# A change to a kernel

A Trainium2 kernel in raw Bass. Each change is traced through the code before it is run; then its result is given, and at the end why.

## The inputs

From the reference program:

~~~python
D_MODEL = 1024
BATCH = 1
SEQ = 512
DEPTH = 1
CTX_LEN = 256
GRID_W = 64
CONV_DIM = D_MODEL
CONV_K = 31
SSM_EXPAND = 2
SSM_INNER = SSM_EXPAND * D_MODEL
SSM_HEAD_DIM = 64
SSM_HEADS = SSM_INNER // SSM_HEAD_DIM
SSM_GROUPS = 8
SSM_HPG = SSM_HEADS // SSM_GROUPS
SSM_STATE = 128
SSM_CONV_K = 5
SSM_CHUNK = 128
SSM_GN = SSM_GROUPS * SSM_STATE
XBC_DIM = SSM_INNER + 2 * SSM_GN
D_FF = 4 * D_MODEL
N_BRANCH = 2
COL_XBC = 0
COL_DT = COL_XBC + XBC_DIM
COL_Z = COL_DT + 2 * SSM_HEADS
COL_GLU = COL_Z + SSM_INNER
COL_GATE = COL_GLU + 2 * CONV_DIM
PROJ_DIM = COL_GATE + N_BRANCH * D_MODEL
EPS = 1e-6
F32 = jnp.float32
_first_inputs = first_inputs
_narrow_inputs = first_inputs
HEAD_DIM = 64
RWKV_HEADS = 8
RWKV_WIDTH = RWKV_HEADS * HEAD_DIM
ATT_Q_HEADS = 8
ATT_KV_HEADS = 2
ATT_GROUP = ATT_Q_HEADS // ATT_KV_HEADS
ATT_WIDTH = ATT_Q_HEADS * HEAD_DIM
KV_WIDTH = ATT_KV_HEADS * HEAD_DIM
WINDOW = 128
BLOCK = 128
DECAY_LORA = 32
ICLR_LORA = 32
GATE_LORA = 96
def setup_inputs(seed=0):
    out = dict(first_inputs(seed))
    for name, value in second_inputs(seed + 1).items():
        if name != "x":
            out[name + "_2"] = value
    for name, value in third_inputs(seed + 2).items():
        if name != "x":
            out[name + "_3"] = value
    return out
def setup_inputs(seed=0):
    import zlib
    import numpy as np
    out = dict(_drawn_inputs(seed))
    spreads = {}
    factors = {'ssm_d': 8.0,
     'gm_ln_g_3': 25.981,
     'gm_ln_b_3': 28.152,
     'gm_b_s_3': 26.518,
     'fox_b_f_3': 48.616,
     'final_norm_g_3': 21.494,
     'ffn_norm_g_3': 3.256,
     'fox_w_o_3': 13.679,
     'ffn_conv_b_3': 3.16,
     'fox_w_qkvf_3': 4.993}
    for name, (base, spread) in spreads.items():
        noise = np.random.default_rng([zlib.crc32(name.encode()), seed]).standard_normal(out[name].shape)
        drawn = base * np.exp(spread * noise) if base else spread * noise
        out[name] = __import__('jax').numpy.asarray(drawn.astype(out[name].dtype))
    for name, factor in factors.items():
        out[name] = (out[name] * factor).astype(out[name].dtype)
    return out
~~~

## The kernel

This version passes the check below. Parts that the changes do not touch are left out, as marked.

~~~python
import math
from contextlib import ExitStack, contextmanager
import concourse.bass as bass
from concourse import mybir
F32 = mybir.dt.float32
F32R = mybir.dt.float32r
ALU = mybir.AluOpType
ACT = mybir.ActivationFunctionType
AX = mybir.AxisListType
P = 128
D = 1024
DB = D // P
T = 512
TC = 256
EPS = 1e-6
RING = 4
# ... lines 17 to 19 left out
        self.eng, self.sem, self.n = eng, sem, 0
        self.at = None
    def tick(self, ins):
        ins.then_inc(self.sem, 1)
        self.n += 1
        return self.n
# ... lines 26 to 34 left out
    def loop(self, iters, per):
        base = self.n
        with self.eng.Fori(0, iters) as i:
            self.at = (i, base, per)
            yield i
            assert self.n - base == per, (self.n - base, per)
        self.at = None
        self.n = base + per * iters
class Stage:
# ... lines 44 to 47 left out
    def sb_twice(self, name, shape):
        with self.nc.sbuf_tensor(f"{self.name}_{name}", shape, F32) as whole:
# ... lines 50 to 53 left out
    def sem(self, name):
        self.sems.append(self.nc.alloc_semaphore(f"{self.name}_{name}"))
        return self.sems[-1]
# ... lines 57 to 62 left out
        self.rows, self.first, self.loads = 0, {}, []
    def add(self, name, *pieces):
        n = pieces[0][1].shape[0]
        self.first[name] = self.rows
# ... lines 67 to 81 left out
def allocate_core(nc, ctx, ins):
    core = Core()
    core.nc, core.ins = nc, ins
    sb = lambda name, shape: ctx.enter_context(nc.sbuf_tensor(name, shape, F32))
    core.ident = sb("ident", [P, P])
    core.mean_of_width = sb("mean_of_width", [P, P])
    core.mean_of_head = sb("mean_of_head", [P, P])
    core.eps = sb("eps", [P, 1])
    core.resid = sb("resid", [P, DB, T])
    par = core.par = Params()
# ... lines 92 to 119 left out
    core.columns = sb("columns", [P, par.tiles * P])
    core.mod = sb("mod", [P, 6 * DB, 2])
    core.cond = sb("cond", [P, DB, 2])
    core.eps2 = sb("eps_squared", [P, 1])[:]
    core.small, core.small_used = sb("small", [P, T]), 0
    core.few = lambda n, rows=P: few_columns(core, n, rows)
    arena = core.arena = Arena(nc, "arena", ARENA)
    core.xs, core.normed, core.ssm_gate = arena.f(XS_AT, XB), arena.f(TOKENS_AT, DB), arena.f(SSM_GATE_AT, DB)
    flat = arena.f(FLATS_AT, ATT_AT - FLATS_AT).rearrange("p b t -> p (b t)")
    wide = 3 * RWB * (T + 1)
    core.shifted = flat[:, 0:wide].rearrange("p (b t) -> p b t", b=3 * RWB)
    core.lora = flat[:, wide:wide + 2 * (T + 1)].rearrange("p (b t) -> p b t", b=2)
    left = wide + 2 * (T + 1)
    core.masks = {"joins": flat[:, left:left + (1 + len(LEVELS)) * P].rearrange("p (n t) -> p n t", t=P)}
    left += (1 + len(LEVELS)) * P
    for name in ("first_join", "upper", "upto"):
        core.masks[name] = flat[:, left:left + P]
        left += P
    core.masks["window"] = arena.f(WINDOW_AT, 2).rearrange("p b (c t) -> p (b c) t", t=2 * P)
    core.att = arena.f(ATT_AT, RWB + 2)
    core.r7 = {n: arena.f(SECOND_AT + k * RWB, RWB) for k, n in enumerate(("lw", "en", "bonus", "g", "eg", "a", "kk", "kn"))}
# ... lines 141 to 145 left out
def column(core, name, k=0, n=1):
    first = core.par.first[name]
# ... lines 148 to 151 left out
SSM_HEADS = SSM_GROUPS * SSM_HPG
SSM_INNER = SSM_HEADS * SSM_P
XB = SSM_INNER // P
BB = SSM_GROUPS
CH = T // P
# ... lines 157 to 161 left out
CONV_K, SHORT_K = 31, 5
# ... lines 163 to 167 left out
def ssd_stage(core, cum_dram, xs, bc_dram, cxb_dram, dt, dta, normed, ssm_gate):
    nc, w_in = core.nc, core.ins["w_in"][0]
    st = Stage(nc, "ssd")
    H, G, R, N = SSM_HEADS, SSM_GROUPS, SSM_HPG, SSM_N
    W = R * SSM_P
    GB = W // P
# ... lines 174 to 181 left out
    over = sb("exp_chunk", [P, CH, 2 * H])
# ... lines 183 to 193 left out
    state = sb("state", [P, 2, CH, W])
# ... lines 195 to 199 left out
    ones, after, before = mix[:, 4, 0, :], mix[:, 4, 1, :], mix[:, 4, 2, :]
# ... lines 201 to 216 left out
    y_done, ys, y_turned, outs = st.sem("y_products"), st.sem("y_sums"), st.sem("y_turned"), st.sem("group_out")
# ... lines 218 to 224 left out
    with nc.Block() as block:
# ... lines 226 to 288 left out
        def _(pe):
# ... lines 290 to 317 left out
            pe.sem_inc(y_done, 8)
            pe.sem_inc(cb_done, 1)
            with pe.Fori(0, G) as g:
# ... lines 321 to 366 left out
                for c in range(CH):
# ... lines 368 to 372 left out
                    ins.then_inc(y_done, 1)
# ... lines 374 to 377 left out
                    ins.then_inc(y_done, 1)
# ... lines 379 to 386 left out
        def _(act):
# ... lines 388 to 397 left out
            with act.Fori(0, G) as g:
                act.wait_ge(weighted, g * 6 + 6)
                for k, out in enumerate((x_tm[:, 0:2, :], x_tm[:, 2:4, :], b_tm[:], xc_tm[:], bc_tm[:])):
                    act.wait_ge(turned, g * 5 + (5 + k + 1))
                    out = out.rearrange("p c w -> p (c w)")
                    act.activation(out, turn[k % 2][:, 0:out.shape[-1]], ACT.Copy).then_inc(taken, 1)
# ... lines 404 to 417 left out
                act.activation(at(ssm_gate, g), side_banks[0][:, :].unsqueeze(1), ACT.Sigmoid).then_inc(side_emptied, 1)
        @block.vector
        def _(dve):
# ... lines 421 to 433 left out
            for half in range(2):
                rows = slice(64 * half, 64 * half + 64)
# ... lines 436 to 438 left out
            with order.loop(G, 2 * (CH - 1) + 2 * CH + GB + 4) as g:
                dve.wait_ge(cb_done, g + 2)
                view = cb_bank[:, :].rearrange("p (c t) -> p c t", c=CH)
# ... lines 442 to 449 left out
                dve.tensor_copy(state[:, 1, CH - 1, :], state_bank[:, W:2 * W]).then_inc(states, 1)
                for j in range(CH - 1):
                    dve.wait_ge(states, g * 4 + (j + 1))
                    for d in range(2):
                        c = j if d == 0 else CH - 1 - j
                        decay = heads(over, c, c + 1, d, g)
                        mark = order.tick(dve.tensor_tensor(off[:, d:d + 1, :].rearrange("p c (r x) -> p c r x", r=R),
                                          state[:, d, c:c + 1, :].rearrange("p c (r x) -> p c r x", r=R), decay, ALU.mult))
                    dve.wait_ge(state_done, g * 4 + (j + 2))
                    order.wait(mark)
                    dve.tensor_tensor(state[:, 0, j + 1, :], off[:, 0, :], state_bank[:, 0:W], ALU.add)
                    dve.tensor_tensor(state[:, 1, CH - 2 - j, :], off[:, 1, :], state_bank[:, W:2 * W], ALU.add).then_inc(states, 1)
                for c in range(CH):
                    dve.wait_ge(y_done, g * 8 + (8 + 2 * c + 1))
# ... lines 464 to 469 left out
                    mark = order.tick(dve.tensor_tensor(y_tm[:, c, :], off[:, 0, :], off[:, 1, :], ALU.add))
                    dve.wait_ge(y_done, g * 8 + (8 + 2 * c + 2))
                    order.wait(mark)
                    dve.tensor_tensor(y_tm[:, c, :], y_tm[:, c, :], diag_banks[c % 2][:, 0:W], ALU.add).then_inc(ys, 1)
                dve.wait_ge(y_turned, g + 1)
                for b in range(GB):
                    x_b = at(xs, g * GB + b)
                    y_b = turn[b][:, :].unsqueeze(1)
                    mark = order.tick(dve.scalar_tensor_tensor(x_b, x_b, skip[:, bass.ds(g * GB + b, 1)], y_b, ALU.mult, ALU.add))
                dve.wait_ge(side_emptied, g * 3 + (3 + GB))
                order.wait(mark)
# ... lines 481 to 484 left out
def first_block(core, scratch):
    nc, ins, arena = core.nc, core.ins, core.arena
    flat = lambda n: arena.f(Front.DT_AT + 2 * n, 2).rearrange("p b t -> p (b t)")[0:2 * SSM_HEADS, 0:T + TC]
    dt, dta = flat(0), flat(1)
    front_blocks(core, ins["x"][0], ins["ctx"][0], scratch, dt, dta)
    with nc.sbuf_tensor("arena_first", [P, Front.RING_AT, T], F32, align_bytes=SLOT):
# ... lines 491 to 493 left out
HEAD = 64
RW = 512
RWB = RW // P
# ... lines 497 to 501 left out
KVW = 128
COL_GATE2 = COL_ATT + RW + 2 * KVW
GN_EPS = 64e-5
QH, KVH, NEG = 8, 2, -1e30
LEVELS = (2, 4, 8, 16, 32)
NH = RW // HEAD
GB2 = 2 * DB
def build_masks(core, order, masks, place):
    pool = order.eng
    rows = lambda half: slice(64 * half, 64 * half + 64)
    window, joins, first_join, upper, upto = (masks[n] for n in ("window", "joins", "first_join", "upper", "upto"))
    same, full = [place[:, 0, n * P:(n + 1) * P] for n in range(2)], place[:, 0, 2 * P:3 * P]
# ... lines 514 to 516 left out
    mark = order.tick(pool.affine_select(out=window[:, 1:CH, 0:P], in_=window[:, 1:CH, 0:P], compare_op=ALU.is_gt, fill=NEG,
                                         base=0, pattern=[[0, CH - 1], [1, P]], channel_multiplier=-1))
    order.wait(mark)
    order.then(pool.affine_select(out=window[:, :, P:2 * P], in_=window[:, :, P:2 * P], compare_op=ALU.is_ge, fill=NEG,
                                  base=0, pattern=[[0, CH], [-1, P]], channel_multiplier=1))
    order.then(pool.affine_select(out=full, in_=full, compare_op=ALU.is_ge, fill=0.0, base=0, pattern=[[1, P]], channel_multiplier=-1))
    order.then(pool.tensor_copy(same[0], core.ident[:]))
    order.then(pool.memset(upto, 0.0))
    for half in range(2):
        order.then(pool.tensor_copy(upto[rows(half), rows(half)], full[rows(half), rows(half)]))
    order.then(pool.tensor_tensor(upper, upto, core.ident[:], ALU.subtract))
    for n in range(1 + len(LEVELS)):
        m = 2 << n
        now, before = same[(n + 1) % 2], same[n % 2]
        order.then(pool.memset(now, 1.0))
        grid = now.rearrange("p (b t) -> p b t", t=m)
        order.then(pool.affine_select(out=grid, in_=grid, compare_op=ALU.is_ge, fill=0.0, base=0, pattern=[[-m, P // m], [0, m]], channel_multiplier=1))
        order.then(pool.affine_select(out=grid, in_=grid, compare_op=ALU.is_ge, fill=0.0, base=m - 1, pattern=[[m, P // m], [0, m]], channel_multiplier=-1))
# ... lines 535 to 538 left out
    order.then(pool.tensor_tensor(first_join, first_join, joins[:, 0, :], ALU.subtract))
def branch_stage(core):
    nc, ins = core.nc, core.ins
    st = Stage(nc, "branch")
    r7, masks = core.r7, core.masks
    y, y_att = r7["lw"], r7["en"]
    NH2 = NH // 2
    shifted, att, arena = core.shifted, core.att, core.arena
    flat = lambda ap: ap.rearrange("p b t -> p (b t)")
# ... lines 548 to 554 stand in the diff
    pt = [arena.f(place + 9 + n, 1)[:, 0, :].rearrange("p (n t) -> p n t", n=4) for n in range(2)]
    w1 = [arena.f(place + 11 + n, 1)[:, 0, :].rearrange("p (h t) -> p h t", h=NH2) for n in range(2)]
    state = [arena.f(place + 13 + n, 1)[:, 0, :].rearrange("p (b t) -> p b t", b=RWB) for n in range(2)]
    sinks = core.few(QH)
# ... lines 559 to 566 stand in the diff
    k_place = shifted[:, RWB:2 * RWB, 1:T + 1].rearrange("p (x n) (h t) -> p x n h t", x=2, h=NH2)
    rb_t, rk_t = k_place[:, 0, :, :, :], k_place[:, 1, :, :, :]
    eg = r7["eg"]
    inv = eg.rearrange("p (x n) (h t) -> p x n h t", x=2, h=NH2)
    x_c = ab_t[:, 0, :, :].rearrange("p h t -> p (h t)")
    u_c = ab_t[:, 1, :, :].rearrange("p h t -> p (h t)")
    banks = st.banks(8)
    w1_bank, t_bank, spare = banks[0:2], banks[2:4], banks[4]
    score_bank, pt_bank, o_bank = banks[5], banks[6], banks[7]
    sem = st.sem
# ... lines 577 to 589 stand in the diff
    NP = 10
    N1 = 2 * len(LEVELS)
    NT = 2 + 2 * N1 - 2
    fill_bank = lambda n: (w1_bank + t_bank)[n % 4]
    wide = lambda m, n=NH2: m.unsqueeze(1).to_broadcast([P, n, P])
    heads = lambda bank: bank[:, :].rearrange("p (h t) -> p h t", h=NH2)
    def added(n, half, turned_too):
        return 2 + 4 * n + (2 if turned_too else 0) + half + 1 - (2 if n == len(LEVELS) - 1 else 0)
    with nc.Block() as block:
        @block.sync
        def _(sp):
            sp.dma_start(sinks, ins["attn_sinks_2"].to_broadcast([P, QH])).then_inc(sinks_in, 16)
        @block.gpsimd
        def _(pool):
            order = Order(pool, p_order)
            order.tick(pool.memset(kd[:, :, 0:P], 0.0))
            order.tick(pool.memset(v_tm_att[:, 0:1, :], 0.0))
            for buf in (q_z, over):
                mark = order.tick(pool.memset(buf, 0.0))
            order.wait(mark)
            for half in range(2):
                ends = eg[rows(half), :, :].rearrange("p b (c t) -> p b c t", t=HEAD)[:, :, :, HEAD - 1:HEAD]
                order.then(pool.tensor_copy(over[rows(half), :, :, half:half + 1], ends))
            pool.sem_inc(pre_over, 1)
            pool.sem_inc(pre_pool, 1)
            pool.sem_inc(prods, NP)
            pool.sem_inc(scored, 4)
            pool.sem_inc(pv_done, 4)
            pool.sem_inc(x_done, 2)
# ... lines 619 to 642 stand in the diff
                    pool.tensor_tensor(joined_ab[:, n, :, :, :].rearrange("p x h t -> p (x h) t"), ab_t.rearrange("p x h t -> p (x h) t"),
                                       wide(joins[:, n + 1, :], NH), ALU.mult).then_inc(joined, 1)
        @block.tensor
        def _(pe):
            for t in range(CH):
                ins_ = pe.transpose(banks[5][:, t * P:(t + 1) * P], att[:, RWB + 1, t * P:(t + 1) * P], core.ident[:])
            ins_.then_inc(pre_pe, 1)
            for j in range(KVH):
                for half in range(2):
                    ins_ = pe.matmul(banks[6 + j][rows(half), :], core.ident[:, HEAD * j:HEAD * (j + 1)], att[:, RWB, :], start=True, stop=True)
                ins_.then_inc(pre_pe, 1)
            pe.wait_ge(pre_copy, 3)
            pe.wait_ge(pre_pool, 1)
            def scores(i, hp):
                pe.wait_ge(q_staged, i * 2 + 2)
# ... lines 658 to 664 stand in the diff
                for n in range(4):
                    ins_ = pe.transpose(pt_bank[:, n * P:(n + 1) * P], s[hp % 2][:, n // 2, n % 2 * P:(n % 2 + 1) * P], core.ident[:])
# ... lines 667 to 715 stand in the diff
                    for x in range(2):
                        pe.wait_ge(t_added, i * NT + (x + 1 if n == 0 else added(n - 1, x, False)))
                        if n == 0:
                            pe.wait_ge(masked, i * NP + NP)
                        for h in range(NH2):
                            ins_ = pe.matmul(w1_bank[x][:, h * P:(h + 1) * P], joined_ab[:, n, x, h, :], inv[:, 0, x, h, :], start=True, stop=True)
                        ins_.then_inc(w1_done, 1)
                    last = n == len(LEVELS) - 1
                    for x in range(2):
# ... lines 725 to 728 left out
                        for h in range(NH2):
                            ins_ = pe.matmul(w1_bank[x][:, h * P:(h + 1) * P], inv[:, 1, x, h, :], w1[x][:, h, :], start=True, stop=True)
                        ins_.then_inc(t_done, 1)
                    for x in range(2):
                        if last:
                            pe.wait_ge(t_added, i * NT + added(n - 1, x, True))
                        for h in range(NH2):
                            ins_ = pe.matmul(t_bank[x][:, h * P:(h + 1) * P], w1[x][:, h, :], inv[:, 1, x, h, :], start=True, stop=True)
                        ins_.then_inc(t_done, 1)
                    if n >= 1:
                        weighted_sum(i, n - 1)
                    if n <= 2:
                        scores(i, n + 1)
                def stay_busy(count):
                    for n in range(count):
                        pe.matmul(t_bank[1][:, n % 4 * P:(n % 4 + 1) * P], core.ident[:], core.resid[:, n % DB, 0:P], start=True, stop=True)
# ... lines 745 to 754 stand in the diff
                        stay_busy(7)
                    pe.wait_ge(s_ready, i * 2 + (par + 1))
                    for b in range(RWB):
                        ins_ = pe.matmul(w1_bank[0][p, b * P:(b + 1) * P], a_i[:, b, p], now[:, b, :], start=False, stop=b == RWB - 1)
                    ins_.then_inc(x_done, 1)
                    for b in range(RWB):
                        pe.matmul(spare[:, b * P + 64 * par:b * P + 64 * par + 64], now[:, b, :], r_i[:, b, p], start=False, stop=False)
                    pe.wait_ge(x_copied, i * 2 + (par + 1))
                    if par == 0:
# ... lines 764 to 770 stand in the diff
                    pe.wait_ge(u_copied, i * 2 + (par + 1))
                    for b in range(RWB):
                        f = slice(b * P, (b + 1) * P)
                        pe.matmul(t_bank[0][:, f], b_tm[p, f], u_c[p, f], start=True, stop=False)
                        ins_ = pe.matmul(t_bank[0][:, f], k_tm[p, f], v_tm[p, f], start=False, stop=True)
# ... lines 776 to 782 stand in the diff
            act.wait_ge(pre_pe, 1)
            act.activation(v_tm_att[:, 1:1 + CH, :], banks[5][:, :].rearrange("p (c t) -> p c t", c=CH), ACT.Copy).then_inc(pre_copy, 1)
            for j in range(KVH):
                act.wait_ge(pre_pe, 2 + j)
# ... lines 787 to 793 stand in the diff
                for n in range(len(LEVELS)):
                    for x in range(2):
                        act.wait_ge(w1_done, i * N1 + (N1 + 2 * n + x + 1))
                        act.activation(w1[x], heads(w1_bank[x]), ACT.Copy).then_inc(w1_copied, 1)
                    if n <= 3:
                        act.wait_ge(top_ready, i * 4 + (n + 1))
                        buf = n % 2
                        for half in range(2):
                            act.activation(s[buf][:, half, :], s[buf][:, half, :], ACT.Exp, bias=top[buf][:, half:half + 1],
                                           accum_out=den[buf][:, half:half + 1]).then_inc(exps, 1)
                        act.activation(sink_e[buf], sink_e[buf], ACT.Exp).then_inc(exps, 1)
                    if n >= 1:
# ... lines 806 to 812 stand in the diff
                    act.activation(x_c[p, :], w1_bank[0][p, :], ACT.Copy).then_inc(x_copied, 1)
# ... lines 814 to 825 stand in the diff
            dve.wait_ge(pre_over, 1)
            dve.sem_inc(s_masked, 1)
            dve.sem_inc(s_ready, 1)
            def softmax_top(i, hp):
# ... lines 830 to 836 stand in the diff
                order.then(dve.tensor_tensor(top[buf], top[buf], sinks[:, h:h + 2], ALU.min))
                dve.tensor_tensor(sink_e[buf], top[buf], sinks[:, h:h + 2], ALU.subtract).then_inc(top_ready, 1)
            def softmax_end(i, hp):
                buf = hp % 2
                dve.wait_ge(exps, i * 12 + (3 * hp + 3))
# ... lines 842 to 851 stand in the diff
                for x in range(2):
                    pair(2 + x, inv[:, 0, x, :, :], first_join)
                dve.wait_ge(masked, i * NP + 4)
                for x in range(2):
                    order.tick(dve.tensor_tensor(inv[:, 1, x, :, :], ab_t[:, x, :, :], wide(joins[:, 0, :]), ALU.mult))
                order.wait(order.n)
                for x in range(2):
                    order.tick(dve.tensor_tensor(inv[:, 1, x, :, :], inv[:, 1, x, :, :], wide(core.ident[:]), ALU.add))
                order.wait(order.n)
                for x in range(2):
                    dve.tensor_tensor(inv[:, 0, x, :, :], inv[:, 0, x, :, :], wide(core.ident[:]), ALU.add).then_inc(t_added, 1)
                for n, (dst, m) in enumerate(((ak_t, upper), (rb_t, upto), (rk_t, upto))):
                    for x in range(2):
                        pair(4 + 2 * n + x, dst[:, x, :, :], m[:])
                softmax_top(i, 0)
                for n in range(len(LEVELS)):
                    last = n == len(LEVELS) - 1
                    for which, bank in ((1, t_bank),) if last else ((0, w1_bank), (1, t_bank)):
                        for x in range(2):
                            done = 4 * n + (0 if last else 2 * which) + x + 1
                            dve.wait_ge(t_done, i * (NT - 2) + done)
                            dst = inv[:, which, x, :, :]
                            dve.tensor_tensor(dst, dst, heads(bank[x]), ALU.add).then_inc(t_added, 1)
                    if n <= 3:
                        softmax_end(i, n)
                    if n <= 2:
                        softmax_top(i, n + 1)
                for par in range(2):
# ... lines 880 to 886 stand in the diff
    st.close()
E3 = 2 * D
EB3 = E3 // P
GROUPS3, GDIM = 8, 256
LN_EPS = 1e-5
F3 = 2 * D
FB3 = F3 // P
FH = 16
NEG3 = -1e30
FIRST_AT, RING_AT, WORK_AT, SECOND_AT, EXTRA_AT, NORMED_AT, ARENA = 0, 32, 44, 50, 72, 82, 98
XS_AT, TOKENS_AT, SSM_GATE_AT = 0, 16, 24
FLATS_AT, ATT_AT, WINDOW_AT, LORA_AT = 0, 17, 23, 25
class Arena:
    def __init__(self, nc, name, blocks):
        self.nc, self.name, self.blocks, self.pieces = nc, name, blocks, 0
    def piece(self, first, n, dtype):
        assert first + n <= self.blocks
        self.pieces += 1
        with ExitStack() as ctx:
            if first:
                ctx.enter_context(self.nc.sbuf_tensor(f"{self.name}_before{self.pieces}", [P, first, T], F32, align_bytes=SLOT))
            held = ctx.enter_context(self.nc.sbuf_tensor(f"{self.name}{self.pieces}", [P, n, T], dtype, align_bytes=SLOT))
        return held[:]
    def f(self, first, n):
        return self.piece(first, n, F32)
# ... lines 912 to 924 left out
class Flow:
    AHEAD = 2
    def __init__(self, st, arena, first, banks, jobs):
        per = STEP_COLS // T
        flat = lambda ap: ap.rearrange("p b t -> p (b t)")
# ... lines 930 to 962 left out
    def load(self, sp, jobs, first=0, end=None):
        for j in jobs:
            for s in range(first, end or j.steps):
# ... lines 966 to 969 left out
                kb, k0 = j.cuts[part], j.first_row[part]
                src = j.w.rearrange("(k p) n -> p k n", p=P)[:, k0:k0 + kb, group * j.cols:(group + 1) * j.cols]
                dst = self.raw[g % RING][:, 0:kb * j.cols].rearrange("p (k n) -> p k n", k=kb)
                sp.dma_start(dst, src).then_inc(self.landed[g % RING], 16)
    def split_high(self, act, q):
# ... lines 975 to 980 left out
        kb, cols = self.shape(g)
        act.activation(self.high[q % self.AHEAD][:, 0:kb * cols], self.raw[g % RING][:, 0:kb * cols], ACT.Copy).then_inc(self.high_done, 1)
    def split_low(self, dve, q):
# ... lines 984 to 987 left out
        kb, cols = self.shape(g)
        dve.tensor_tensor(self.low[g % RING][:, 0:kb * cols], self.raw[g % RING][:, 0:kb * cols],
                          self.high[q % self.AHEAD][:, 0:kb * cols].bitcast(F32), ALU.subtract).then_inc(self.low_done, 1)
    def bank(self, j, n):
        return self.banks[(j.bank0 + n) % len(self.banks)][0:j.m, 0:j.cols if j.tokens else j.widths[n % j.units]]
    def multiply(self, pe, j, after=None):
# ... lines 994 to 1025 left out
        self.core, self.arena, self.st = core, core.arena, Stage(core.nc, name)
# ... lines 1027 to 1034 left out
class Front:
    DT_AT, RING_AT, HIGH_AT, LOW_AT, CONTEXT_AT, PAD_AT, BC_AT, EV_AT, COND_AT, CXB_AT, PROD_AT = 32, 36, 48, 56, 64, 72, 84, 88, 89, 90, 94
# ... lines 1037 to 1040 left out
    def __init__(self, core, x, ctx_in, u_dram, bc_dram, cxb_dram):
        self.core, self.x, self.ctx_in, self.u_dram, self.bc_dram, self.cxb_dram = core, x, ctx_in, u_dram, bc_dram, cxb_dram
        nc, arena, ins = core.nc, core.arena, core.ins
        st = self.st = Stage(nc, "front")
        sem = st.sem
        flat = lambda ap: ap.rearrange("p b t -> p (b t)")
# ... lines 1047 to 1062 left out
        self.one, self.a_exp = core.few(1, 2 * SSM_HEADS), core.few(1, 2 * SSM_HEADS)
        self.banks = st.banks(8)
        self.ada_banks, self.mod_bank = self.banks[5:7], self.banks[7]
        self.zeroed, self.constants, self.params_in = sem("zeroed"), sem("constants"), sem("params_in")
# ... lines 1067 to 1084 left out
        one = lambda w, by, ready=None: Work(w, [lat], (DB,), P, by=by, ready=ready)
        two = lambda w, n: Work(w, [lat, con], (DB,), P, by="dve", ready=None if n else con_ready, ready_at=1, widths=(T, TC))
# ... lines 1087 to 1106 left out
    def sync(self, sp):
# ... lines 1108 to 1112 left out
        for b in range(DB):
            if b in self.POOL_B:
                sp.wait_ge(self.pool_conv, (self.POOL_B.index(b) + 1) * (CONV_K - 1))
            else:
                sp.wait_ge(self.v_conv, [c for pair in self.DVE_PAIRS for c in pair].index(b) + 1)
# ... lines 1118 to 1120 left out
        core = self.core
# ... lines 1122 to 1128 left out
        for half in range(2):
# ... lines 1130 to 1136 left out
        for half in self.halves:
            pool.memset(half, 0.0).then_inc(self.padded, 1)
        order = Order(pool, self.pool_conv)
# ... lines 1140 to 1147 left out
        core, flow, units = self.core, self.flow, self.units
        tiles = core.par.tiles
# ... lines 1150 to 1227 left out
        core, flow, units, par = self.core, self.flow, self.units, self.core.par
        order = Order(act, self.a_order)
        act.wait_ge(self.zeroed, 1)
        for tile, row, n, col, ap in par.loads:
# ... lines 1232 to 1256 left out
        context, taps, before = 0, 0, None
# ... lines 1258 to 1314 left out
        core = self.core
# ... lines 1316 to 1335 left out
        core, flow, order = self.core, self.flow, Order(act, self.dt_parts)
# ... lines 1337 to 1341 left out
        order.n = 0
        flow.wait_emptied(act, j, 1)
        order.then(act.activation(self.dta, self.dt, ACT.Abs, bias=column(core, "ssm_dt_bias")[0:H2, :]))
        order.then(act.activation(self.dta, self.dta, ACT.Exp, scale=-1.0))
# ... lines 1346 to 1348 left out
        core, flow, units = self.core, self.flow, self.units
        order = self.order = Order(dve, self.v_order)
        tiles = core.par.tiles
# ... lines 1352 to 1372 left out
        both = lambda name, k, n: column(core, name, k, n).unsqueeze(2).to_broadcast([P, n, 2])
# ... lines 1374 to 1418 left out
        core, flow, order = self.core, self.flow, self.order
        out, out_c = self.places(n)
        rows = [(out, 0, T, self.centered)] + ([(out_c, 1, TC, self.centered_c)] if out_c is not None else [])
# ... lines 1422 to 1440 left out
        core, order = self.core, self.order
# ... lines 1442 to 1485 left out
    def __init__(self, rg, name, weight, from_done, whole=False, before=None):
        self.rg, self.core, self.weight, self.from_done, self.whole, self.before = rg, rg.core, weight, from_done, whole, before
        sem = lambda what: rg.st.sem(f"{name}_{what}")
        self.high_done, self.low_done, self.squared, self.added = sem("high"), sem("low"), sem("squared"), sem("added")
        self.summed, self.rooted, self.ready = sem("summed"), sem("rooted"), sem("factor")
        self.per = 2 if before else 1
        self.sums = self.per * (DB - 1) + (1 if before else 0)
# ... lines 1493 to 1535 left out
    def root(self, act, bank, n=1, eps=None):
        act.wait_ge(self.summed, n)
        act.activation(self.rg.rms, bank[:, :], ACT.Sqrt, bias=eps or self.core.eps[:]).then_inc(self.rooted, 1)
    def root_of_tokens(self, act, bank, n, eps=None):
# ... lines 1540 to 1550 left out
        self.rg, sem = rg, lambda what: rg.st.sem(f"{name}_{what}")
        arena = rg.arena
        self.whole, self.low, self.high = arena.f(FIRST_AT, F2B), arena.r(FIRST_AT, F2B), arena.r(SECOND_AT, F2B)
        self.silu_done, self.high_done, self.low_done, self.resid_done = sem("silu"), sem("hidden_high"), sem("hidden_low"), sem("resid")
        self.order = sem("vector_order")
# ... lines 1556 to 1568 left out
        before = self.into.before
# ... lines 1570 to 1579 left out
        before = self.into.before
# ... lines 1581 to 1600 left out
        order = Order(dve, self.order)
# ... lines 1602 to 1837 left out
class ConvFfn:
    RAW, TAPS = 4, 3
# ... lines 1840 to 1966 left out
    def rows(self, half):
        return slice(self.DH * half, self.DH * half + self.DH)
# ... lines 1969 to 2961 left out
~~~

## The check

Each version is built for the chip and then run in the instruction-level simulator with its race detector on. The run must end, and the outputs must be finite and agree with the reference within bounds. A version can fail by a data race, a semaphore race, a deadlock, NaN or inf, wrong values, a read of memory that it has not written, or a refusal by the build. The simulator fills memory that was never written with NaN and refuses most reads of bytes that still belong to an earlier tile.

## Change 1, to the kernel above

~~~diff
--- before.py
+++ after.py
@@ -548,7 +548,6 @@
     place = NORMED_AT
     kd = flat(arena.f(place, 3))[:, 0:KVH * (P + T)].rearrange("p (h t) -> p h t", h=KVH)
     v_tm_att = flat(arena.f(place + 3, 2))[:, 0:(1 + CH) * KVW].rearrange("p (c w) -> p c w", c=1 + CH)
-    v_i = flat(arena.f(place + 3, 2))[:, (1 + CH) * KVW:(3 + CH) * KVW].rearrange("p (c w) -> p c w", c=2)
     window, joins, first_join, upper, upto = (masks[n] for n in ("window", "joins", "first_join", "upper", "upto"))
     q_z = arena.f(place + 5, 2).rearrange("p x (b t) -> p x b t", b=RWB)
     s = [arena.f(place + 7 + n, 1)[:, 0, :].rearrange("p (h k) -> p h k", h=2) for n in range(2)]
@@ -559,8 +558,6 @@
     top, den, sink_e = ([core.few(2) for n in range(2)] for what in range(3))
     over = core.few(RWB * 2 * CH * 2).rearrange("p (b c x) -> p b c x", b=RWB, c=2 * CH)
     place = LORA_AT
-    a_i, r_i, w_i = (arena.f(place + n, 1)[:, 0, :].rearrange("p (b t) -> p b t", b=RWB) for n in range(3))
-    b_z, k_z = (arena.f(place + 3 + 2 * n, 2).rearrange("p x (b t) -> p x b t", b=RWB) for n in range(2))
     b_tm, k_tm, v_tm = (arena.f(place + 7 + n, 1)[:, 0, :] for n in range(3))
     ab_t, ak_t = (arena.f(place + 10 + 2 * n, 2).rearrange("p x (h t) -> p x h t", h=NH2) for n in range(2))
     joined_ab = arena.f(place + 14, 2 * len(LEVELS)).rearrange("p (n x) (h t) -> p n x h t", x=2, h=NH2)
@@ -577,13 +574,12 @@
     v_order, p_order = sem("vector_order"), sem("pool_order")
     sinks_in, pre_pool, zeroed, pre_pe = sem("sinks_in"), sem("constants"), sem("zeroed"), sem("kv_products")
     pre_copy, pre_over = sem("kv_copied"), sem("state_decay_ready")
-    b_staged, a_staged, r_staged = sem("b_k_v_staged"), sem("a_staged"), sem("r_staged")
     turned, token_major = sem("factors_turned"), sem("factors_token_major")
     prods, masked, joined = sem("pair_products"), sem("pair_masked"), sem("joins_masked")
     w1_done, w1_copied, t_done, t_added = sem("join_products"), sem("join_copied"), sem("inverse_products"), sem("inverse_added")
     x_done, x_copied, u_done, u_copied = sem("rhs_products"), sem("rhs_copied"), sem("u_products"), sem("u_copied")
     s_done, s_ready, y_done, y_copied = sem("state_products"), sem("state_ready"), sem("y_products"), sem("y_copied")
-    q_staged, v_staged, scored, s_masked, top_ready = sem("q_staged"), sem("v_staged"), sem("scores_done"), sem("scores_masked"), sem("score_max_ready")
+    q_staged, scored, s_masked, top_ready = sem("q_staged"), sem("scores_done"), sem("scores_masked"), sem("score_max_ready")
     exps, probs, p_turned, p_copied = sem("exps"), sem("probs_ready"), sem("probs_turned_done"), sem("probs_copied")
     pv_done, o_copied, held = sem("pv_products"), sem("attention_copied"), sem("products_held")
     rows = lambda par: slice(64 * par, 64 * par + 64)
@@ -619,24 +615,11 @@
             pool.sem_inc(y_done, 1)
             pool.sem_inc(w1_done, N1)
             pool.wait_ge(pre_copy, 3)
-            pool.wait_ge(zeroed, 3)
-            with pool.Fori(0, CH) as i:
-                pool.wait_ge(prods, i * NP + NP)
-                for n, (src, dst) in enumerate(((r7["a"], b_z), (r7["kn"], k_z))):
-                    for half in range(2):
-                        pool.tensor_copy(dst[rows(half), half, :, :], src[rows(half), :, bass.ds(i * P, P)]).then_inc(b_staged, 1)
-                        pool.wait_ge(b_staged, i * 5 + (2 * n + half + 1))
-                pool.tensor_copy(w_i, shifted[:, 2 * RWB:3 * RWB, bass.ds(i * P + 1, P)]).then_inc(b_staged, 1)
+            for i in range(CH):
                 pool.wait_ge(scored, i * 4 + 4)
                 for half in range(2):
-                    pool.tensor_copy(q_z[rows(half), half, :, :], att[rows(half), 0:RWB, bass.ds(i * P, P)]).then_inc(q_staged, 1)
-                    pool.wait_ge(q_staged, i * 2 + (half + 1))
-                pool.wait_ge(pv_done, i * 4 + 4)
-                pool.tensor_copy(v_i, v_tm_att[:, bass.ds(i, 2), :]).then_inc(v_staged, 1)
-                pool.wait_ge(x_done, i * 2 + 2)
-                pool.tensor_copy(a_i, r7["kk"][:, :, bass.ds(i * P, P)]).then_inc(a_staged, 1)
-                pool.wait_ge(y_done, i + 1)
-                pool.tensor_copy(r_i, shifted[:, 0:RWB, bass.ds(i * P + 1, P)]).then_inc(r_staged, 1)
+                    pool.tensor_copy(q_z[rows(half), half, :, :], att[rows(half), 0:RWB, i * P:(i + 1) * P]).then_inc(q_staged, 1)
+                    pool.wait_ge(q_staged, i * 2 + half + 1)
                 pool.wait_ge(t_added, i * NT + 2)
                 pool.wait_ge(w1_done, i * N1 + N1)
                 for n in range(len(LEVELS)):
@@ -658,7 +641,7 @@
                 pe.wait_ge(s_masked, i * 4 + (hp + 1))
                 for half in range(2):
                     ins_ = pe.matmul(score_bank[:, half * 2 * P:(half + 1) * 2 * P], q_z[:, half, hp, :],
-                                     kd[:, hp // 2, bass.ds(i * P, 2 * P)], start=True, stop=True)
+                                     kd[:, hp // 2, i * P:(i + 2) * P], start=True, stop=True)
                 ins_.then_inc(scored, 1)
             def weighted_sum(i, hp):
                 pe.wait_ge(probs, i * 4 + (hp + 1))
@@ -667,49 +650,40 @@
                 ins_.then_inc(p_turned, 1)
                 if hp == 0:
                     pe.wait_ge(o_copied, i + 1)
-                    pe.wait_ge(v_staged, i + 1)
                 pe.wait_ge(p_copied, i * 4 + (hp + 1))
                 kv = hp // 2
                 for half in range(2):
                     for kb in range(2):
-                        ins_ = pe.matmul(o_bank[rows(half), hp * P:(hp + 1) * P], v_i[:, kb, kv * HEAD:(kv + 1) * HEAD],
+                        ins_ = pe.matmul(o_bank[rows(half), hp * P:(hp + 1) * P], v_tm_att[:, i + kb, kv * HEAD:(kv + 1) * HEAD],
                                          pt[hp % 2][:, 2 * half + kb, :], start=kb == 0, stop=kb == 1)
                 ins_.then_inc(pv_done, 1)
-            with pe.Fori(0, CH) as i:
+            pe.wait_ge(zeroed, 1)
+            for i in range(CH):
+                now_of = lambda buf, first=0: buf[:, :, first + i * P:first + (i + 1) * P]
+                a_i, b_i, k_i = now_of(r7["kk"]), now_of(r7["a"]), now_of(r7["kn"])
+                r_i, w_i = now_of(shifted[:, 0:RWB, :], 1), now_of(shifted[:, 2 * RWB:3 * RWB, :], 1)
                 def fill(n):
                     if 4 <= n < 7:
                         pe.wait_ge(token_major, i * 3 + (n - 3))
                     elif n >= 7:
                         pe.wait_ge(masked, i * NP + (n - 6))
                     return fill_bank(n)
-                pe.wait_ge(b_staged, i * 5 + 5)
                 pe.wait_ge(s_ready, i * 2 + 1)
                 pe.wait_ge(y_copied, i + 1)
-                for n, src in enumerate((b_z, k_z, w_i)):
+                for n, src in enumerate((b_i, k_i, w_i)):
                     bank = fill(n)
                     for b in range(RWB):
-                        out = bank[:, b * P:(b + 1) * P]
-                        if src is w_i:
-                            ins_ = pe.transpose(out, src[:, b, :], core.ident[:])
-                        else:
-                            for half in range(2):
-                                ins_ = pe.matmul(out, src[:, half, b, :], core.ident[:], start=half == 0, stop=half == 1)
+                        ins_ = pe.transpose(bank[:, b * P:(b + 1) * P], src[:, b, :], core.ident[:])
                     ins_.then_inc(turned, 1)
-                pe.wait_ge(a_staged, i + 1)
-                whole = lambda buf: lambda half, b: buf[:, b, :]
-                one = lambda buf: lambda half, b: buf[:, half, b, :]
                 n = 3
-                for left, right in ((one(b_z), whole(a_i)), (whole(a_i), one(b_z)), (one(k_z), whole(a_i)),
-                                    (one(b_z), whole(r_i)), (one(k_z), whole(r_i))):
-                    if n == 9:
-                        pe.wait_ge(r_staged, i + 1)
-                    for x in range(2):
-                        bank = fill(n)
-                        for h in range(NH2):
-                            head = x * NH2 + h
-                            ins_ = pe.matmul(bank[:, h * P:(h + 1) * P], left(head % 2, head // 2), right(head % 2, head // 2), start=True, stop=True)
-                        ins_.then_inc(prods, 1)
-                        n += 1
+                for left, right in ((b_i, a_i), (a_i, b_i), (k_i, a_i), (b_i, r_i), (k_i, r_i)):
+                    pair = fill(n), fill(n + 1)
+                    for b in range(RWB):
+                        for half in range(2):
+                            ins_ = pe.matmul(pair[half][:, b * P:(b + 1) * P], left[rows(half), b, :], right[rows(half), b, :], start=True, stop=True)
+                            if b == RWB - 1:
+                                ins_.then_inc(prods, 1)
+                    n += 2
                 scores(i, 0)
                 for n in range(len(LEVELS)):
                     pe.wait_ge(joined, i * len(LEVELS) + (n + 1))
@@ -745,10 +719,10 @@
                 value = lambda h: v_tm[:, h * HEAD:(h + 1) * HEAD]
                 for h in range(NH):
                     x_out = w1_bank[0][:, h * HEAD:(h + 1) * HEAD]
-                    pe.matmul(x_out, ak_t[:, h // NH2, h % NH2, :], value(h), start=h == 0, stop=False)
+                    pe.matmul(x_out, ak_t[:, h % 2, h // 2, :], value(h), start=h == 0, stop=False)
                 for h in range(NH):
                     y_out = spare[rows(h % 2), h // 2 * P:(h // 2 + 1) * P]
-                    pe.matmul(y_out, value(h), rk_t[:, h // NH2, h % NH2, :], start=h < 2, stop=False)
+                    pe.matmul(y_out, value(h), rk_t[:, h % 2, h // 2, :], start=h < 2, stop=False)
                 for par in range(2):
                     p, now = rows(par), state[par]
                     if par:
@@ -764,7 +738,7 @@
                         pe.wait_ge(t_added, i * NT + NT)
                     pe.sem_inc(held, 1)
                     for h in range(NH):
-                        ins_ = pe.matmul(w1_bank[1][p, h * HEAD:(h + 1) * HEAD], inv[p, 1, h // NH2, h % NH2, p],
+                        ins_ = pe.matmul(w1_bank[1][p, h * HEAD:(h + 1) * HEAD], inv[p, 1, h % 2, h // 2, p],
                                          x_c[p, h * HEAD:(h + 1) * HEAD], start=True, stop=True)
                     ins_.then_inc(u_done, 1)
                     stay_busy(3)
@@ -776,7 +750,7 @@
                     ins_.then_inc(s_done, 1)
                 for h in range(NH):
                     y_out = spare[rows(h % 2), h // 2 * P:(h // 2 + 1) * P]
-                    ins_ = pe.matmul(y_out, u_c[:, h * HEAD:(h + 1) * HEAD], rb_t[:, h // NH2, h % NH2, :], start=False, stop=h >= NH - 2)
+                    ins_ = pe.matmul(y_out, u_c[:, h * HEAD:(h + 1) * HEAD], rb_t[:, h % 2, h // 2, :], start=False, stop=h >= NH - 2)
                 ins_.then_inc(y_done, 1)
         @block.scalar
         def _(act):
@@ -787,7 +761,7 @@
                 act.activation(kd[:, j, P:P + T], banks[6 + j][:, :], ACT.Copy).then_inc(pre_copy, 1)
             act.sem_inc(o_copied, 1)
             act.sem_inc(y_copied, 1)
-            with act.Fori(0, CH) as i:
+            for i in range(CH):
                 for n, dst in enumerate((b_tm, k_tm, v_tm)):
                     act.wait_ge(turned, i * 3 + (n + 1))
                     act.activation(dst, fill_bank(n)[:, :], ACT.Copy).then_inc(token_major, 1)
@@ -806,7 +780,7 @@
                         act.wait_ge(p_turned, i * 4 + n)
                         act.activation(pt[(n - 1) % 2].rearrange("p n t -> p (n t)"), pt_bank[:, :], ACT.Copy).then_inc(p_copied, 1)
                 act.wait_ge(pv_done, i * 4 + 8)
-                act.activation(y_att[:, :, bass.ds(i * P, P)], o_bank[:, :].rearrange("p (b t) -> p b t", b=RWB), ACT.Copy).then_inc(o_copied, 1)
+                act.activation(y_att[:, :, i * P:(i + 1) * P], o_bank[:, :].rearrange("p (b t) -> p b t", b=RWB), ACT.Copy).then_inc(o_copied, 1)
                 for par in range(2):
                     p = rows(par)
                     act.wait_ge(x_done, i * 2 + (par + 3))
@@ -814,12 +788,11 @@
                     act.wait_ge(u_done, i * 2 + (par + 1))
                     act.activation(u_c[p, :], w1_bank[1][p, :], ACT.Copy).then_inc(u_copied, 1)
                 act.wait_ge(y_done, i + 2)
-                act.activation(y[:, :, bass.ds(i * P, P)], spare[:, :].rearrange("p (b t) -> p b t", b=RWB), ACT.Copy).then_inc(y_copied, 1)
+                act.activation(y[:, :, i * P:(i + 1) * P], spare[:, :].rearrange("p (b t) -> p b t", b=RWB), ACT.Copy).then_inc(y_copied, 1)
         @block.vector
         def _(dve):
             order = Order(dve, v_order)
-            for buf in (state[0], b_z, k_z):
-                dve.memset(buf, 0.0).then_inc(zeroed, 1)
+            dve.memset(state[0], 0.0).then_inc(zeroed, 1)
             dve.wait_ge(sinks_in, 16)
             order.then(dve.tensor_scalar(sinks, sinks, -1.0, None, ALU.mult))
             dve.wait_ge(pre_pool, 1)
@@ -830,7 +803,7 @@
                 buf, h = hp % 2, 2 * hp
                 dve.wait_ge(scored, i * 4 + (4 + hp + 1))
                 view = score_bank[:, :].rearrange("p (h k) -> p h k", h=2)
-                dve.scalar_tensor_tensor(s[buf], view, HEAD ** -0.5, window[:, bass.ds(i, 1), :].to_broadcast([P, 2, 2 * P]),
+                dve.scalar_tensor_tensor(s[buf], view, HEAD ** -0.5, window[:, i:i + 1, :].to_broadcast([P, 2, 2 * P]),
                                          ALU.mult, ALU.add).then_inc(s_masked, 1)
                 dve.wait_ge(s_masked, i * 4 + (hp + 2))
                 order.then(dve.tensor_reduce(top[buf], s[buf], axis=AX.X, op=ALU.max, negate=True))
@@ -842,10 +815,9 @@
                 order.then(dve.tensor_tensor(den[buf], den[buf], sink_e[buf], ALU.add))
                 order.then(dve.reciprocal(den[buf], den[buf]))
                 dve.tensor_tensor(s[buf], s[buf], den[buf].unsqueeze(2).to_broadcast([P, 2, 2 * P]), ALU.mult).then_inc(probs, 1)
-            PER = 4 * 4 + 2 * 2 + 2
-            with order.loop(CH, PER) as i:
+            for i in range(CH):
                 def pair(n, dst, m):
-                    dve.wait_ge(prods, i * NP + (NP + n + 1))
+                    dve.wait_ge(prods, i * NP + (NP + n // 2 * 2 + 2))
                     dve.tensor_tensor(dst, heads(fill_bank(n + 3)), wide(m), ALU.mult).then_inc(masked, 1)
                 for x in range(2):
                     pair(x, ab_t[:, x, :, :], upper)
@@ -880,7 +852,7 @@
                     dve.wait_ge(s_done, i * 2 + (par + 1))
                     new = state[1 - par]
                     order.then(dve.tensor_tensor(new, state[par][:], t_bank[0][:, :].rearrange("p (b v) -> p b v", b=RWB), ALU.add))
-                    decay = over[:, :, bass.ds(i * 2 + par, 1), :].rearrange("p b c x -> p b (c x)").unsqueeze(3).to_broadcast([P, RWB, 2, HEAD])
+                    decay = over[:, :, i * 2 + par:i * 2 + par + 1, :].rearrange("p b c x -> p b (c x)").unsqueeze(3).to_broadcast([P, RWB, 2, HEAD])
                     view = new.rearrange("p b (x v) -> p b x v", x=2)
                     dve.tensor_tensor(view, view, decay, ALU.mult).then_inc(s_ready, 1)
                     dve.wait_ge(s_ready, i * 2 + (par + 2))
~~~

### Trace

1. Hunks, in order.
- `v_i` removed; `a_i, r_i, w_i, b_z, k_z` buffers removed; sems `b_staged, a_staged, r_staged, v_staged` removed.
- Pool: loop unrolled, only the `q_z` copy is kept; waits on `zeroed`, `prods`, `pv_done`, `x_done`, `y_done` go.
- PE `scores` and `weighted_sum`: static slices of `kd` and `v_tm_att[:, i + kb, ...]`.
- PE loop unrolled; new `pe.wait_ge(zeroed, 1)`; operands are views of `r7["kk"]`, `r7["a"]`, `r7["kn"]`, `shifted`; three transposes; pair products become K=64 matmuls into `fill(n), fill(n + 1)`.
- Head index becomes `[h % 2, h // 2]` for `ak_t, rk_t, inv, rb_t`.
- ACT and DVE loops unrolled; DVE zeroes only `state[0]`; `pair` waits on `NP + n // 2 * 2 + 2`.

2. Banks and `fill` waits. `fill_bank(n)` is bank `n % 4`. Pairs: n=3,4 give banks 3,0; 5,6 give 1,2; 7,8 give 3,0; 9,10 give 1,2; 11,12 give 3,0. At i=0, `fill(4)` waits `token_major` ≥ 1 (b_tm copied out of bank 0), `fill(5), fill(6)` wait 2 and 3, `fill(7), fill(8)` wait `masked` ≥ 1, 2 (DVE reads of banks 3, 0), up to `fill(12)` at 6. At i=3 the last is 36. From the second pair on, both waits precede the first matmul of the pair, and in the first pair `fill(4)`'s wait does, so each bank with a `fill` wait is free when written.

3. `prods`. Each pair increments twice, at `b == RWB - 1` for half 0 and half 1: ten per trip, equal to NP. Pool adds 10 at the start. At i=0 `pair(0)` and `pair(1)` wait 12, `pair(2), pair(3)` wait 14, `pair(8), pair(9)` wait 20; at i=3, 42 to 50, with 50 the final total. The value 12 is reached only with both PE increments; the Trainium skill, "PSUM — Partial Sum Buffer", states that matmuls start and complete in program order, so all eight writes have landed. A cycle? `fill(7), fill(8)` need `masked` 2, which needs `prods` 12, given by the first pair. `fill(11), fill(12)` need 6, which needs 16, given by the third pair. PE never waits on a product it has not yet issued.

4. Row tiles. Half 0 reads partitions 0 to 63, half 1 reads 64 to 127; `left` and `right` start on the same partition. The same PSUM page forbids different row tiles in one bank at once. Within a pair the halves go to `pair[0]` and `pair[1]`, different banks. Across pairs: half 0 always takes banks 3 or 1, half 1 banks 0 or 2, so one bank keeps one row tile. Earlier full-array transposes into banks 0 to 2 are complete, since ACT's `token_major` follows `turned`. Bank 3's last earlier writers are the previous trip's `stay_busy` matmuls, followed in order by the `y_done` matmul that `y_copied` ≥ i+1 covers. Later w1 matmuls wait `masked` ≥ `i * NP + NP`.

5. Values. Before, head = 4x + h sat in bank x, column block h, as (half `head % 2`, block `head // 2`), with the zero-padded operand cancelling the other half. Now bank x = half and column block = b, so head h sits at `[h % 2, h // 2]`; a K=64 product over `rows(half)` is the same sum. All four head-indexed reads (`ak_t, rk_t, inv[p, 1, ...], rb_t`) use the new index. The inverse levels act on `(x, h)` alike for `joined_ab`, `inv`, `w1`, so the layout does not matter there. The transpose of `b_i[:, b, :]` equals the former sum of two half products with `ident`.

6. Aliasing: `rb_t, rk_t` live in `k_place = shifted[:, RWB:2 * RWB, ...]`, blocks 4 to 7, while `r_i` reads blocks 0 to 3 and `w_i` blocks 8 to 11; disjoint. `inv` aliases `eg`, `y` is `r7["lw"]`, `y_att` is `r7["en"]`; none is `kk`, `a` or `kn`. No printed line in the stage writes the new direct operands or rewrites `v_tm_att` after `pre_copy`, so the removed write-after-read waits guarded only removed buffers. Their writers are an earlier stage, left out; the pool read the same names before. `v_tm_att[:, i + kb]` reaches index 4 of 5, written by the pool memset (index 0, ordered before `pre_pool`) and ACT; PE waits `pre_copy` 3 and `pre_pool` 1. `kd` slice ends at 5·128 = 640 = P + T.

7. `zeroed`. DVE later reads `state[0]` after `s_done`, and PE reads it after `s_ready`; PE's `wait_ge(zeroed, 1)` precedes both, which restores the order formerly carried through pool and `b_staged`.

8. Pool's own increments. `pool.sem_inc(scored, 4)` is now followed by `wait_ge(pre_copy, 3)` and `wait_ge(scored, 4)`. PE increments of `scored` need `q_staged` ≥ 2, posted by pool afterwards, so they follow the +4. For `prods`, `x_done`, `y_done`, `w1_done`, `pv_done`, the former chain through `b_staged` placed pool's increments before PE's first product. Is it lost? `prods` +10 is issued after `pool.sem_inc(pre_pool, 1)`, and PE waits only `pre_pool` before its products.

9. Test of that question. DVE waits `prods` ≥ 12. Without the +10, PE can post at most six: `fill(9)` needs `masked` 3, and even `fill(7)` needs `masked` 1, which needs DVE past 12; so at most four. The value 12 therefore requires the +10 and at least two PE increments, whatever the arrival order: with +10 late, the counter jumps from 4 to 14 and PE's first two are included. With it early, 12 is met by 10+1+1. In every order the set needed is the +10 and PE's first two, so the wait has one meaning. Whether the detector still flags a jump over the waited value, the Trainium skill does not say; in time, the sequencer-only `sem_inc` follows `pre_pool` directly, long before PE passes `pre_copy`, `s_ready` and three transposes. `x_done`, `y_done`, `w1_done`, `pv_done` increments by PE come after `q_staged`, hence after pool's.

10. `q_z` and `joined_ab`. Trip i overwrites `q_z` after `scored` ≥ 4i+4: at i=1 that is 8, all four score products of trip 0. `joined_ab` writes wait `w1_done` ≥ 10i+10, and `t_added` ≥ `i * NT + 2`, which follows DVE's `masked` wait on `ab_t`. At i=1 pool waits 22, past trip 0's total of 20. `q_z`'s memset is ordered by `order.wait(mark)`.

11. DVE `order` outside `order.loop`: with `self.at` None the marks are plain running counts, as before the loop; `wait` and `then` are left out. Running totals stay small: `v_order` 1 + 22·4, `t_added` 80, `masked` 40.

12. Weighing. Counts, banks, layouts and initialisation close. The riskiest new access is the alternating row-tile matmul into `pair[half]`, closed by `pair = fill(n), fill(n + 1)` giving each half its own bank, with `n // 2 * 2 + 2` holding DVE until both finish. A lesser risk is the looser order of the +10 on `prods`. The version is expected to pass.

Verdict before the run: it passes the check (chance of passing: 77 in 100).

### Result

The version passed the check. It also gave the right result on a Trainium2 chip.

## Why change 1 passed

A near version failed with a data race:

~~~text
PsumBankConflict: PSUM bank conflict (core 0): PE WRITE(branch_bank3) and the earlier PE WRITE(branch_bank3) both use PSUM bank 3, partitions 0-31, and nothing orders them: the earlier instruction is PE instruction #7982 and engine PE is only synchronized with PE instructions through #7969. PSUM collision: two Tensor Engine matmuls from different row tiles (stationary operands at SBUF partitions 0 and 64, tiling mode 64x128) write the same PSUM bank quadrant (partitions 0-127 and 0-127) without ordering. The PE array runs different row tiles of one tiling mode concurrently; on trn2 this is NRT error 1004 (PSUM_COLLISION) at 4 or more fp32 columns per matmul and silently wrong sums at 1-2 col [cut]
~~~

From that version to this one (the hunks that bear on the fault; 8 others are left out):

~~~diff
--- before.py
+++ after.py
@@ -632,8 +638,9 @@
             pe.wait_ge(pre_pool, 1)
             def scores(i, hp):
+                pe.wait_ge(q_staged, i * 2 + 2)
                 pe.wait_ge(s_masked, i * 4 + (hp + 1))
                 for half in range(2):
-                    ins_ = pe.matmul(score_bank[:, half * 2 * P:(half + 1) * 2 * P], att[rows(half), hp, i * P:(i + 1) * P],
-                                     kd[rows(half), hp // 2, i * P:(i + 2) * P], start=True, stop=True)
+                    ins_ = pe.matmul(score_bank[:, half * 2 * P:(half + 1) * 2 * P], q_z[:, half, hp, :],
+                                     kd[:, hp // 2, i * P:(i + 2) * P], start=True, stop=True)
                 ins_.then_inc(scored, 1)
             def weighted_sum(i, hp):
@@ -669,14 +676,13 @@
                         ins_ = pe.transpose(bank[:, b * P:(b + 1) * P], src[:, b, :], core.ident[:])
                     ins_.then_inc(turned, 1)
-                of_head = lambda buf, head: buf[rows(head % 2), head // 2, :]
                 n = 3
                 for left, right in ((b_i, a_i), (a_i, b_i), (k_i, a_i), (b_i, r_i), (k_i, r_i)):
-                    for x in range(2):
-                        bank = fill(n)
-                        for h in range(NH2):
-                            head = x * NH2 + h
-                            ins_ = pe.matmul(bank[:, h * P:(h + 1) * P], of_head(left, head), of_head(right, head), start=True, stop=True)
-                        ins_.then_inc(prods, 1)
-                        n += 1
+                    pair = fill(n), fill(n + 1)
+                    for b in range(RWB):
+                        for half in range(2):
+                            ins_ = pe.matmul(pair[half][:, b * P:(b + 1) * P], left[rows(half), b, :], right[rows(half), b, :], start=True, stop=True)
+                            if b == RWB - 1:
+                                ins_.then_inc(prods, 1)
+                    n += 2
                 scores(i, 0)
                 for n in range(len(LEVELS)):
~~~

The riskiest place is the pair products. With `b_z` and `k_z` removed, each product contracts over 64 partitions, `left[rows(half), b, :]`, so the two halves are different row tiles. The Trainium skill, "PSUM — Partial Sum Buffer", states that different row tiles may not write one bank at the same time and that software must keep them apart.

The near version kept `bank = fill(n)` and took operands from `buf[rows(head % 2), head // 2, :]`. With n = 3, `fill_bank` gives bank 3, and heads 0 and 1 write it back to back from partitions 0 and 64 with no wait. That matches the message: `branch_bank3`, stationary operands at partitions 0 and 64, PE synchronized only through #7969 while the earlier write is #7982.

This version writes `pair[half]` with `pair = fill(n), fill(n + 1)`. Half 0 takes banks 3, 1, 3, 1, 3 and half 1 takes 0, 2, 0, 2, 0, so among the pair products no bank sees both row tiles. Head h then sits at `[h % 2, h // 2]`, which `ak_t`, `rk_t`, `inv` and `rb_t` use. Keeping `q_z` leaves `scores` at 128 partitions; the near version's `att[rows(half), ...]` into one `score_bank` would likely conflict too (not run, as the check stopped earlier).

The trace in hindsight. Step 4 decided it: each half of a pair owns its bank. Step 8 is false in "PE waits only `pre_pool` before its products": PE also waits `pre_copy` 3, `zeroed`, `s_ready`, `y_copied` and `token_major`, though none of these follows the +10. The pass settles step 9's doubt for this run: the detector raised no semaphore race on `prods`. It also bears out step 6, which rested on left-out writers of `r7` and `shifted`, and step 11, which rested on the left-out `wait` and `then`.

To carry over. When zero-padded 128-partition matmul operands are replaced by slices starting at partitions 0 and 64, list the PSUM bank that each half writes. Consecutive matmuls of one tiling mode from the two halves that write the same partitions need different banks, or a wait or an explicit drain between them, and any head index that follows the bank layout must change with it.
